# A change to a kernel

A Trainium2 kernel in Tile. Each change is traced through the code before it is run; then its result is given, and at the end why.

## The inputs

From the reference program:

~~~python
D_MODEL = 1024
BATCH = 1
SEQ = 256
DEPTH = 2
MLA_HEADS = 4
MLA_NOPE = 128
MLA_ROPE = 64
MLA_V = 128
MLA_Q_RANK = 384
MLA_KV_RANK = 256
ROPE_THETA = 10000.0
DIFF_HEADS = 4
DIFF_QK = 64
DIFF_V = 2 * DIFF_QK
MIX_WIDTH = MLA_HEADS * MLA_V + DIFF_HEADS * DIFF_V
IN_SIZES = (MLA_Q_RANK, MLA_KV_RANK, MLA_ROPE,
            DIFF_HEADS * 2 * DIFF_QK, DIFF_HEADS * 2 * DIFF_QK, DIFF_HEADS * DIFF_V)
IN_COLS = MLA_Q_RANK + MLA_KV_RANK + MLA_ROPE + 3 * DIFF_HEADS * 2 * DIFF_QK
NUM_BUCKETS = 32
MAX_DISTANCE = 128
D_FF_DENSE = 2816
N_EXPERTS = 8
TOP_K = 2
D_FF_EXPERT = 3584
N_DENSE = (DEPTH + 1) // 2
N_MOE = DEPTH // 2
DN_ALPHA = (2 * DEPTH) ** 0.25
DN_BETA = (8 * DEPTH) ** -0.25
BLOCK_Q = 128
kernel_name = "hybrid_mla_diffattn_deepnorm_moe"
_drawn_inputs = setup_inputs
def setup_inputs(seed: int = 0) -> dict:
    key = jax.random.key(seed)
    ks = jax.random.split(key, 24)
    def nrm(k, shape, scale):
        return jax.random.normal(k, shape, jnp.float32) * scale
    col_scale = jnp.concatenate([jnp.ones((IN_COLS - DIFF_HEADS * DIFF_V,), jnp.float32),
                                 jnp.full((DIFF_HEADS * DIFF_V,), DN_BETA, jnp.float32)])
    return {
        "x": nrm(ks[0], (BATCH, SEQ, D_MODEL), 1.0),
        "rel_bias": nrm(ks[1], (NUM_BUCKETS, DIFF_HEADS), 0.5),
        "w_in": nrm(ks[2], (DEPTH, D_MODEL, IN_COLS), D_MODEL ** -0.5) * col_scale,
        "mla_q_norm": 1.0 + nrm(ks[3], (DEPTH, MLA_Q_RANK), 0.02),
        "mla_kv_norm": 1.0 + nrm(ks[4], (DEPTH, MLA_KV_RANK), 0.02),
        "mla_w_uq": nrm(ks[5], (DEPTH, MLA_Q_RANK, MLA_HEADS * (MLA_NOPE + MLA_ROPE)), MLA_Q_RANK ** -0.5),
        "mla_w_uk": nrm(ks[6], (DEPTH, MLA_KV_RANK, MLA_HEADS * MLA_NOPE), MLA_KV_RANK ** -0.5),
        "mla_w_uv": nrm(ks[7], (DEPTH, MLA_KV_RANK, MLA_HEADS * MLA_V), MLA_KV_RANK ** -0.5 * DN_BETA),
        "diff_lambda": nrm(ks[8], (DEPTH, 4, DIFF_QK), 0.1),
        "diff_norm": 1.0 + nrm(ks[9], (DEPTH, DIFF_V), 0.02),
        "w_o": nrm(ks[10], (DEPTH, MIX_WIDTH, D_MODEL), MIX_WIDTH ** -0.5 * DN_BETA),
        "ln1_g": 1.0 + nrm(ks[11], (DEPTH, D_MODEL), 0.02),
        "ln1_b": nrm(ks[12], (DEPTH, D_MODEL), 0.02),
        "ln2_g": 1.0 + nrm(ks[13], (DEPTH, D_MODEL), 0.02),
        "ln2_b": nrm(ks[14], (DEPTH, D_MODEL), 0.02),
        "ffn_w_gate": nrm(ks[15], (N_DENSE, D_MODEL, D_FF_DENSE), D_MODEL ** -0.5 * DN_BETA),
        "ffn_w_up": nrm(ks[16], (N_DENSE, D_MODEL, D_FF_DENSE), D_MODEL ** -0.5 * DN_BETA),
        "ffn_w_down": nrm(ks[17], (N_DENSE, D_FF_DENSE, D_MODEL), D_FF_DENSE ** -0.5 * DN_BETA),
        "moe_router": nrm(ks[18], (N_MOE, D_MODEL, N_EXPERTS), D_MODEL ** -0.5),
        "moe_w_gate": nrm(ks[19], (N_MOE, N_EXPERTS, D_MODEL, D_FF_EXPERT), D_MODEL ** -0.5 * DN_BETA),
        "moe_w_up": nrm(ks[20], (N_MOE, N_EXPERTS, D_MODEL, D_FF_EXPERT), D_MODEL ** -0.5 * DN_BETA),
        "moe_w_down": nrm(ks[21], (N_MOE, N_EXPERTS, D_FF_EXPERT, D_MODEL), D_FF_EXPERT ** -0.5 * DN_BETA),
    }
def setup_inputs(seed=0):
    import zlib
    import numpy as np
    out = dict(_drawn_inputs(seed))
    spreads = {}
    factors = {'mla_q_norm': 8.0, 'mla_kv_norm': 8.0, 'diff_lambda': 4.604, 'diff_norm': 8.0}
    for name, (base, spread) in spreads.items():
        noise = np.random.default_rng([zlib.crc32(name.encode()), seed]).standard_normal(out[name].shape)
        drawn = base * np.exp(spread * noise) if base else spread * noise
        out[name] = __import__('jax').numpy.asarray(drawn.astype(out[name].dtype))
    for name, factor in factors.items():
        out[name] = (out[name] * factor).astype(out[name].dtype)
    return out
~~~

## The kernel

This version passes the check below. Parts that the changes do not touch are left out, as marked.

~~~python
import math
from contextlib import ExitStack, nullcontext
import numpy as np
import concourse.bass as bass
import concourse.bacc as bacc
import concourse.tile as tile
from concourse import mybir
from concourse.bass_utils import run_bass_kernel_spmd
from concourse.masks import make_identity
F32 = mybir.dt.float32
F32R = mybir.dt.float32r
BF16 = mybir.dt.bfloat16
I32 = mybir.dt.int32
AF = mybir.ActivationFunctionType
ALU = mybir.AluOpType
AX = mybir.AxisListType
PSUM = bass.MemoryType.PSUM
DRAM = bass.MemoryType.DRAM
P = 128
S = 256
D = 1024
KD = D // P
DEPTH = 2
HEADS = 4
NOPE, ROPE = 128, 64
QR, KVR = 384, 256
FF = 2816
E = 8
FE = 3584
RAW, RAW2 = 4, 2
ORDER = [3, 0, 1, 4, 5, 6, 7, 2]
BOUNDS = [32, 64, 96, 128, 160]
NBUCKET = 32
MAXDIST = 128
ALPHA = (2 * DEPTH) ** 0.25
NEG = -1.0e30
C_KV, C_KR, C_DQ, C_DK, C_DV = 384, 640, 704, 1216, 1728
_INS = ['x', 'rel_bias', 'w_in', 'mla_q_norm', 'mla_kv_norm', 'mla_w_uq', 'mla_w_uk', 'mla_w_uv',
# ... lines 39 to 57 left out
def bcast(ap, n=P):
    return bass.AP(tensor=ap.tensor, offset=ap.offset, ap=[[0, n]] + [list(d) for d in ap.ap])
class Route:
    def __init__(self, nc, a, pool, n_experts):
        self.nc, self.pool, self.n = nc, pool, n_experts
        gp, dve = nc.gpsimd, nc.vector
        self.rt = pool.tile([P, KD, E], F32, name="rt")
        self.rt_dram = a['moe_router'][0].rearrange("(k p) e -> p k e", p=P)
        self.iota = pool.tile([P, S], BF16, name="iota")
        gp.iota(self.iota, pattern=[[1, S]], base=0, channel_multiplier=0, allow_small_or_imprecise_dtypes=True)
        self.oh = pool.tile([P, 2, P], F32, name="oh")
    def fetch(self):
        self.nc.gpsimd.dma_start(self.rt, self.rt_dram)
    def logits(self, ps_pool, xT, ident, tmp):
        nc, gp, self.tmp = self.nc, self.nc.gpsimd, tmp
        dve, act, pe = nc.vector, nc.scalar, nc.tensor
        self.tri = tmp.tile([P, 2, P], BF16, name="tri")
# ... lines 75 to 77 left out
        self.low = tmp.tile([P, E, E], F32, name="low")
# ... lines 79 to 81 left out
        rh = tmp.tile([P, KD, E], F32R, name="rth")
        rl = tmp.tile([P, KD, E], F32R, name="rtl")
        act.activation(rh, self.rt, AF.Copy)
        dve.tensor_sub(rl, self.rt, rh.bitcast(F32))
        ps = ps_pool.tile([P, 512], F32, name="tr")
# ... lines 87 to 91 left out
        lt = tmp.tile([E, S], F32, name="lt")
        dve.tensor_copy(lt, ps[:E, :S])
        tp = ps_pool.tile([P, 512], F32, name="tr")
        for t in range(2):
            pe.transpose(tp[:, t * E:(t + 1) * E], lt[:, t * P:(t + 1) * P], ident[:E, :E])
        self.lg = tmp.tile([P, 2, E], F32, name="lg")
        dve.tensor_copy(self.lg.rearrange("p t e -> p (t e)"), tp[:, :2 * E])
    def choose(self):
        pool, dve, lg = self.pool, self.nc.vector, self.lg
        cmp = self.tmp.tile([P, 2, E, E], F32, name="cmp")
        eq = self.tmp.tile([P, 2, E, E], F32, name="eq")
        rank = self.tmp.tile([P, 2, E], F32, name="rank")
        self.maskf = pool.tile([P, 2, E], F32, name="maskf")
        self.maskb = pool.tile([P, 2, E], BF16, name="maskb")
# ... lines 106 to 116 left out
    def places(self, ps_pool):
        nc, pool, tri, maskb, lg = self.nc, self.pool, self.tri, self.maskb, self.lg
        dve, act, pe = nc.vector, nc.scalar, nc.tensor
        ps = ps_pool.tile([P, 512], F32, name="tr")
# ... lines 121 to 125 left out
        self.pos = pool.tile([P, 2, E], F32, name="pos")
        dve.tensor_copy(self.pos.rearrange("p t e -> p (t e)"), ps[:, :2 * E])
        kf = self.tmp.tile([P, E], F32, name="kf")
        self.kind = pool.tile([P, E], I32, name="kind")
# ... lines 130 to 134 left out
        nv = self.tmp.tile([P, 4], F32, name="nv")
        self.gate = gate = pool.tile([P, 2, E], F32, name="gate")
# ... lines 137 to 144 left out
    def kinds(self):
        return [self.nc.values_load(self.kind[0:1, e:e + 1], min_val=0, max_val=len(BOUNDS)) for e in range(self.n)]
def body(ctx, nc, tc, a, out, n_experts=E):
    sync, act, dve, pool, pe = nc.sync, nc.scalar, nc.vector, nc.gpsimd, nc.tensor
    const = ctx.enter_context(tc.tile_pool(name="const", bufs=1))
    raw = ctx.enter_context(tc.tile_pool(name="raw", bufs=RAW))
    dram = ctx.enter_context(tc.tile_pool(name="dram", bufs=1, space=DRAM))
    ident = const.tile([P, P], F32, name="ident")
    make_identity(nc, ident)
    neghalf = const.tile([P, 8], F32, name="neghalf")
    pool.memset(neghalf, -0.5)
    x_sb = const.tile([P, 2, D], F32, name="x_sb")
    def load(ap, src):
        sync.dma_start(ap, src)
        return ap
    def piece(src, parts=1):
        k, n = src.shape[1], src.shape[2]
        t = raw.tile([P, 4096], F32, name="piece")
        v = t[:, :k * n].rearrange("p (a b) -> p a b", b=n)
        for i in range(parts):
            ks = slice(i * k // parts, (i + 1) * k // parts)
            load(v[:, ks], src[:, ks])
        return v
    def rows(ap):
        return ap.rearrange("(k p) f -> p k f", p=P)
    ps_acc = ctx.enter_context(tc.tile_pool(name="ps_acc", bufs=4, space=PSUM))
    ps_mm = ctx.enter_context(tc.tile_pool(name="ps_mm", bufs=2, space=PSUM))
    ps_tr = ctx.enter_context(tc.tile_pool(name="ps_tr", bufs=2, space=PSUM))
    hd = const.tile([P, 2, 512], F32, name="hd")
    route = Route(nc, a, const, n_experts)
    attn = ExitStack()
    units = attn.enter_context(tc.tile_pool(name="units", bufs=1))
    pre = attn.enter_context(tc.tile_pool(name="pre", bufs=1))
    edge = ctx.enter_context(tc.tile_pool(name="edge", bufs=1, side="right"))
    with tc.tile_pool(name="split", bufs=4, side="right") as sp, \
            tc.tile_pool(name="work", bufs=1, side="right") as wk:
        for t in range(2):
            load(x_sb[:, t], a['x'][0, t * P:(t + 1) * P])
        rope = pre.tile([P, 2, 2, 32], F32, name="rope")
        buck = pre.tile([NBUCKET + 1, 2 * S], F32, name="cT0")
        relb = pre.tile([NBUCKET + 1, HEADS], F32, name="relb")
        lamp = pre.tile([P, DEPTH, 4, 64], F32, name="aT1")
        gq = pre.tile([P, DEPTH, 3], F32, name="gq")
        gkv = pre.tile([P, DEPTH, 2], F32, name="gkv")
        gd = pre.tile([P, DEPTH], F32, name="gd")
        bias = pre.tile([P, HEADS, S], F32, name="bias")
        mask = pre.tile([P, S], F32, name="mask")
        neglam = pre.tile([P, DEPTH], F32, name="neglam")
# ... lines 193 to 196 left out
        def small_operands():
            sync.dma_start(relb[:NBUCKET], a['rel_bias'])
            sync.dma_start(buck, a['c_bucket'])
            sync.dma_start(lamp, bcast(a['diff_lambda']))
            sync.dma_start(rope, a['c_rope'].rearrange("(t p) c d -> p t c d", p=P))
            with nc.allow_non_contiguous_dma(reason="a few hundred norm weights"):
                sync.dma_start(gq, a['mla_q_norm'].rearrange("l (k p) -> p l k", p=P))
                sync.dma_start(gkv, a['mla_kv_norm'].rearrange("l (k p) -> p l k", p=P))
                sync.dma_start(gd, a['diff_norm'].rearrange("l p -> p l"))
        def bias_tables():
            tabp = ps_tr.tile([P, 512], F32, name="tr")
            pe.matmul(tabp[:HEADS], relb, buck, start=True, stop=True)
            tab = pre.tile([HEADS, 2 * S], F32, name="cT1")
            dve.tensor_copy(tab, tabp[:HEADS])
            tabd = dram.tile([HEADS, 2 * S], F32, name="tabd")
            pool.dma_start(tabd, tab)
            shifted = pre.tile([P, HEADS, S], F32, name="aT0")
            pool.dma_start(shifted, bass.AP(tensor=tabd.tensor, offset=tabd.offset,
                                            ap=[[1, P], [2 * S, HEADS], [1, S]]))
            return shifted
        def bias_flipped(shifted):
            flip = pre.tile([P, P], F32, name="do")
# ... lines 219 to 221 left out
            for hp in range(2):
                fl = ps_tr.tile([P, 512], F32, name="tr")
# ... lines 224 to 226 left out
            lam = wk.tile([P, DEPTH, 2], F32, name="ss")
            lprod = pre.tile([P, DEPTH * 2, 64], F32, name="ropet")
# ... lines 229 to 238 left out
        def split_into(h, lo, src, after=None):
            hi = act.activation(h, src, AF.Copy)
            with tc.issue_after(after.ins) if after else nullcontext():
                return hi, dve.tensor_sub(lo, src, h.bitcast(F32))
        def split(src, after=None):
            k, n = src.shape[1], src.shape[2]
            h = sp.tile([P, 1024], F32R, name="wh")
            lo = sp.tile([P, 1024], F32R, name="wl")
            hv = h[:, :k * n].rearrange("p (a b) -> p a b", b=n)
            lv = lo[:, :k * n].rearrange("p (a b) -> p a b", b=n)
            split_into(hv, lv, src, after or (norm[-1] if norm else None))
            return hv, lv
        def edge_halves():
            e = edge.tile([P, 2048], F32, name="half")
            return e[:, :D], e[:, D:]
        def early_split(src, parts):
            pair = [p_.rearrange("p (a b) -> p a b", b=src.shape[2]).bitcast(F32R) for p_ in parts]
            split_into(*pair, src)
            return pair
        UNITS = ["qT", "kT", "v", "L0", "L1a", "L1b", "cq", "rk"]
        def unit(name):
            return units.tile([P, 1024], F32, name=name)
        def split_units(srcs):
            out_ = []
            for i, src in enumerate(srcs):
                pair = [unit(UNITS[2 * i + j])[:, :].rearrange("p (a b) -> p a b", b=src.shape[2]).bitcast(F32R)
                        for j in range(2)]
                split_into(*pair, src)
                out_.append(tuple(pair))
            return out_
        def mm3(ps, lt, rt, start, stop):
            pe.matmul(ps, lt[1], rt[0], start=start, stop=False)
            pe.matmul(ps, lt[0], rt[0], start=False, stop=False)
            pe.matmul(ps, lt[0], rt[1], start=False, stop=stop)
        def products(parts):
            for ps, lt, rt, start, stop in parts:
                pe.matmul(ps, lt[0], rt[0], start=start, stop=False)
                pe.matmul(ps, lt[0], rt[1], start=False, stop=False)
            for ps, lt, rt, start, stop in parts:
                pe.matmul(ps, lt[1], rt[0], start=False, stop=stop)
        def at(pair, *idx):
            return tuple(p[idx] for p in pair)
        ALL = slice(None)
        TS = [slice(t * P, (t + 1) * P) for t in range(2)]
        xT = [wk.tile([P, 2, KD, P], F32R, name=n) for n in ("xTh", "xTl")]
        mT = xT
        def to_xT(t, ps_pool=ps_tr, tag="tr"):
            for q in range(2):
                tp = ps_pool.tile([P, 512], F32, name=tag)
                for j in range(4):
                    k = 4 * q + j
                    pe.transpose(tp[:, j * P:(j + 1) * P], x_sb[:, t, k * P:(k + 1) * P], ident)
                last = split_into(*at(xT, ALL, t, slice(4 * q, 4 * q + 4)), tp.rearrange("p (k n) -> p k n", k=4))
            return last
        def power(dst, src, n):
            pool.tensor_tensor(dst, src, neghalf[:, :n], ALU.pow)
        def gain_bias(g, b, l):
            gt, bt = edge_halves()
            pool.dma_start(gt, bcast(a[g][l]))
            pool.dma_start(bt, bcast(a[b][l]))
            return gt, bt
        def layer_norm(t, gb, src):
            st = wk.tile([P, 2, 6], F32, name="st", bufs=2)
# ... lines 302 to 305 left out
            mv = wk.tile([P, 2], F32, name="mv", bufs=2)
            rs = wk.tile([P, 1], F32, name="rs", bufs=2)
# ... lines 308 to 316 left out
        def proj_T(pc, n, evac):
            for m in range(n):
                w = split(pc[:, :, m * P:(m + 1) * P])
                ps = ps_mm.tile([P, 512], F32, name="mm")
                for k in range(KD):
                    mm3(ps[:, :S], at(w, ALL, k), at(xT, ALL, ALL, k), k == 0, k == KD - 1)
                evac(m, ps[:, :S])
        def proj(pc, lT, kt, evac):
            ks, n = pc.shape[1], pc.shape[2]
            pss = [ps_acc.tile([P, 512], F32, name="acc") for _ in range(2)]
            for k0 in range(0, ks, 2):
                kn = min(2, ks - k0)
                w = split(pc[:, k0:k0 + kn])
                for k in range(k0, k0 + kn):
                    for t in range(2):
                        mm3(pss[t][:, :n], at(lT, ALL, t, kt + k), at(w, ALL, k - k0), k == 0, k == ks - 1)
            for t in range(2):
                evac(t, pss[t][:, :n])
        def bank(i):
            return ps_acc.tile([P, 512], F32, name="acc") if i // 2 % 2 else ps_mm.tile([P, 512], F32, name="mm")
        def copy_to(dst):
            return lambda i, ps: act.activation(dst[:, i], ps, AF.Copy)
        def out_proj(pss, lT, w, wk0, k, t, first, last):
            for hf in range(2):
                mm3(pss[t][hf], at(lT, ALL, t, k), at(w, ALL, wk0, slice(hf * 512, (hf + 1) * 512)), first, last)
        def mixer(l, begin):
# ... lines 343 to 348 left out
            pukv = raw.tile([P, 4096], F32, name="piece")
# ... lines 350 to 356 left out
            dv = pre.tile([P, 2, 512], F32, name="dv")
            slabs = [pdv[:, k:k + 2] for k in range(0, KD, 2)]
            ps = [ps_mm.tile([P, 512], F32, name="mm") for _ in range(2)]
            def values(t, k):
                return ps[t], at(xT, ALL, t, k), at(wdv[k // 2], ALL, k % 2), k == 0, k == KD - 1
# ... lines 362 to 378 left out
            cT = [pre.tile([P, 2, 5, P], F32, name=f"cT{j}").bitcast(F32R) for j in range(2)]
            cq = unit("cq")[:, :2 * QR].rearrange("p (t n) -> p t n", t=2)
            ck = pre.tile([P, 2, KVR], F32, name="ck")
            ss = wk.tile([P, 4], F32, name="ss")
# ... lines 383 to 385 left out
            def rotate(dst, src, t, n):
                c = rope[:, t, 0].unsqueeze(1).to_broadcast([P, n, 32])
                s = rope[:, t, 1].unsqueeze(1).to_broadcast([P, n, 32])
                tmp = pre.tile([P, 4, 2, 32], F32, name="ropet")
                sv = src.rearrange("p n (two d) -> p n two d", two=2)
                dv_ = dst.rearrange("p n (two d) -> p n two d", two=2)
                for hf in range(2):
                    dve.tensor_mul(dv_[:, :, hf], sv[:, :, hf], c)
                    dve.tensor_mul(tmp[:, :n, hf], sv[:, :, 1 - hf], s)
                dve.tensor_sub(dv_[:, :, 0], dv_[:, :, 0], tmp[:, :n, 0])
                dve.tensor_add(dv_[:, :, 1], dv_[:, :, 1], tmp[:, :n, 1])
            raw_c = [None] * 4
            def square_sum(i0, dst, n):
                def f(t, ps):
                    raw_c[i0 + t] = ps
                    act.activation(dst[:, t, :n], ps[:, :n], AF.Square, accum_out=ss[:, i0 + t:i0 + t + 1])
                return f
# ... lines 403 to 405 left out
            wuv = early_split(puv, [pre.tile([P, 1024], F32, name=f"aT{j}") for j in range(2)])
# ... lines 407 to 412 left out
            krr = pre.tile([P, 2, 2, 64], F32, name="qr")
            for t in range(2):
                dve.tensor_scalar(cq[:, t], raw_c[t], ss[:, t:t + 1], None, op0=ALU.mult)
                dve.tensor_scalar(ck[:, t, :KVR], raw_c[2 + t][:, :KVR], ss[:, 2 + t:3 + t], None, op0=ALU.mult)
                for j0, n, src, g in ((0, 3, cq, gq), (3, 2, ck, gkv)):
                    tp = ps_tr.tile([P, 512], F32, name="tr")
# ... lines 419 to 427 left out
                tp = ps_tr.tile([P, 512], F32, name="tr")
# ... lines 429 to 433 left out
            def transposed(src, dst, i):
                for kt in range(i + 1):
                    tp = ps_tr.tile([P, 512], F32, name="tr")
                    for h in range(HEADS):
                        pe.transpose(tp[:, h * P:(h + 1) * P], src[:, h, kt * P:(kt + 1) * P], ident)
                    act.activation(dst[kt][:, :, TS[i]], tp.rearrange("p (h n) -> p h n", h=HEADS), AF.Copy)
            def softmax(L):
                nm = wk.tile([P, 4], F32, name="nm", bufs=4)
                sm = wk.tile([P, 4], F32, name="sm", bufs=4)
                dve.tensor_reduce(nm, L, axis=AX.X, op=ALU.max, negate=True)
                for h in range(HEADS):
                    act.activation(L[:, h], L[:, h], AF.Exp, bias=nm[:, h:h + 1], accum_out=sm[:, h:h + 1])
                dve.reciprocal(sm, sm)
                return sm
            def query(h):
                w = split(puq[:, :, h * 192:h * 192 + P])
                ps = bank(h)
                for k in range(3):
                    mm3(ps[:, :S], at(w, ALL, k), at(cT, ALL, ALL, k), k == 0, k == 2)
                act.activation(qnT[:, h], ps[:, :S], AF.Copy)
            diff_L = []
            for i in range(2):
                kn = (i + 1) * P
                off = (1 - i) * P
                if i == 0:
                    L0 = unit("L0").rearrange("p (c h n) -> p c h n", c=2, h=HEADS)
                    L = [L0[:, c] for c in range(2)]
                else:
                    L = [unit(n).rearrange("p (h n) -> p h n", h=HEADS) for n in ("L1a", "L1b")]
# ... lines 463 to 493 left out
            wr = [sp.tile([P, 1024], F32R, name=n)[:, :768].rearrange("p (k h d) -> p k h d", k=3, h=HEADS)
# ... lines 495 to 498 left out
            for t in range(2):
                ps = ps_acc.tile([P, 512], F32, name="acc")
# ... lines 501 to 503 left out
                qr = pre.tile([P, HEADS, 64], F32, name="qr")
                rotate(qr, ps[:, :S].rearrange("p (h d) -> p h d", h=HEADS), t, HEADS)
                tp = ps_tr.tile([P, 512], F32, name="tr")
# ... lines 507 to 516 left out
            for t in range(2):
                ps = ps_acc.tile([P, 512], F32, name="acc")
# ... lines 519 to 521 left out
            aT = [pre.tile([P, HEADS, S], F32, name=f"aT{kt}") for kt in range(2)]
            for i in range(2):
                transposed(diff_L[i][0], aT, i)
                ps = ps_acc.tile([P, 512], F32, name="acc")
# ... lines 526 to 529 left out
                o = pre.tile([P, HEADS, P], F32, name="do")
                pv = ps.rearrange("p (h d) -> p h d", h=HEADS)
                sq = wk.tile([P, 4], F32, name="sq", bufs=2)
# ... lines 533 to 540 left out
                tp = ps_tr.tile([P, 512], F32, name="tr")
# ... lines 542 to 548 left out
            for i in range(2):
                kn = (i + 1) * P
                off = (1 - i) * P
                L = diff_L[i][1]
                pss = [ps_mm.tile([P, 512], F32, name="mm") for _ in range(2)]
# ... lines 554 to 561 left out
                for hh in range(2):
                    dve.scalar_tensor_tensor(
                        L.rearrange("p (hp hh) n -> p hh hp n", hh=2)[:, hh],
                        pss[hh].rearrange("p (h n) -> p h n", h=2)[:, :, :kn],
                        (NOPE + ROPE) ** -0.5, mask[:, off:off + kn].unsqueeze(1).to_broadcast([P, 2, kn]),
                        op0=ALU.mult, op1=ALU.add)
                sm = softmax(L)
                for h in range(HEADS):
                    dve.tensor_scalar(L[:, h], L[:, h], sm[:, h:h + 1], None, op0=ALU.mult)
                mla_L.append(L)
            gb = gain_bias('ln1_g', 'ln1_b', l)
            pss = [[ps_acc.tile([P, 512], F32, name="acc") for _ in range(2)] for _ in range(2)]
            def latent_values(i):
                ps = ps_mm.tile([P, 512], F32, name="mm")
                for h in range(HEADS):
                    hs = slice(h * P, (h + 1) * P)
                    for kt in range(i + 1):
                        pe.matmul(ps[:, hs], v[:, kt, hs], aT[kt][:, h, TS[i]], start=kt == 0, stop=kt == i)
                split_into(*at(mT, ALL, i, slice(0, 4)), ps.rearrange("p (h n) -> p h n", h=HEADS))
            for k in range(4):
                w = split(pwo[1][:, k:k + 1], first_scaled)
                for t in range(2):
                    out_proj(pss, mT, w, 0, 4 + k, t, k == 0, False)
                if k < 2:
                    transposed(mla_L[k], aT, k)
# ... lines 587 to 589 left out
            for t in range(2):
                for k in range(4):
                    out_proj(pss, mT, w[k], 0, k, t, False, k == 3)
            def finish(t):
                norm.append(layer_norm(t, gb, pss[t]))
                to_xT(t)
            return finish
        def dense_ffn(l, begin):
            gb = gain_bias('ln2_g', 'ln2_b', l)
            wg, wu, wd = rows(a['ffn_w_gate'][0]), rows(a['ffn_w_up'][0]), rows(a['ffn_w_down'][0])
            nf = FF // P
            chunks = [(0, 2)] + [(c0, 4) for c0 in range(2, nf, 4)]
            pss = None
            for c0, cn in chunks:
                cs = slice(c0 * P, (c0 + cn) * P)
                pc = [piece(w[:, :, cs]) for w in (wg, wu)]
                pd = piece(wd[:, c0:c0 + cn])
                hT = [pre.tile([P, 2, 4, P], F32, name=f"aT{j}").bitcast(F32R) for j in range(2)]
                if c0 == 0:
                    w = split_units([p_[:, k:k + 4] for p_ in pc for k in (0, 4)])
                    pst = [[p_.tile([P, 512], F32, name=n) for _ in range(2)] for p_, n in ((ps_mm, "mm"), (ps_acc, "acc"))]
                    for t in range(2):
                        begin(t)
                        ps = pst[t]
                        products([(ps[m][:, :S], at(xT, ALL, t, k), at(w[2 * m + k // 4], ALL, k % 4),
                                   k == 0, k == KD - 1) for m in range(2) for k in range(KD)])
                    for t in range(2):
                        ps = pst[t]
                        sg = wk.tile([P, S], F32, name="sg", bufs=2)
                        act.activation(sg, ps[0][:, :S], AF.Silu)
                        dve.tensor_mul(sg, sg, ps[1][:, :S])
                        tp = ps_tr.tile([P, 512], F32, name="tr")
                        for j in range(2):
                            pe.transpose(tp[:, j * P:(j + 1) * P], sg[:, j * P:(j + 1) * P], ident)
                        split_into(*at(hT, ALL, t, slice(0, 2)), tp[:, :S].rearrange("p (j n) -> p j n", j=2))
                    pss = [[ps_acc.tile([P, 512], F32, name="acc") for _ in range(2)] for _ in range(2)]
                else:
                    for j in range(cn):
                        ps = ps_mm.tile([P, 512], F32, name="mm")
                        for m in range(2):
                            w = split(pc[m][:, :, j * P:(j + 1) * P])
                            for k in range(KD):
                                mm3(ps[:, m * S:(m + 1) * S], at(w, ALL, k), at(xT, ALL, ALL, k), k == 0, k == KD - 1)
                        sg = wk.tile([P, S], F32, name="sg", bufs=2)
                        act.activation(sg, ps[:, :S], AF.Silu)
                        dve.tensor_mul(sg, sg, ps[:, S:])
                        split_into(*at(hT, ALL, ALL, j), sg.rearrange("p (t n) -> p t n", t=2))
                if c0 + cn < nf:
                    for j in range(cn):
                        w = split(pd[:, j:j + 1])
                        for t in range(2):
                            out_proj(pss, hT, w, 0, j, t, c0 + j == 0, False)
                else:
                    w = [split(pd[:, j:j + 1]) for j in range(cn)]
                    for t in range(2):
                        for j in range(cn):
                            out_proj(pss, hT, w[j], 0, j, t, False, j == cn - 1)
            def finish(t):
                norm.append(layer_norm(t, gb, pss[t]))
                to_xT(t)
            return finish
# ... lines 651 to 655 left out
        raw2 = ctx.enter_context(tc.tile_pool(name="raw2", bufs=RAW2))
        gate = ExitStack()
        units = gate.enter_context(tc.tile_pool(name="gate", bufs=1))
        tmp = gate.enter_context(tc.tile_pool(name="route", bufs=1))
        w0 = []
        for n in ('moe_w_gate', 'moe_w_up'):
            w0.append(piece(rows(a[n][0, ORDER[0]])[:, :, :512], 2))
        w0[0] = split_units([w0[0][:, k:k + 2] for k in range(0, KD, 2)])
        begin(0)
        w0[1] = [split(w0[1][:, k:k + 2]) for k in range(0, KD, 2)]
        def first_chunk(t, m):
            products([(ps[t][m], at(xT, ALL, t, k), at(w0[m][k // 2], ALL, k % 2), k == 0, k == KD - 1)
                      for k in range(KD)])
        def first_hidden(t):
            act.activation(hd[:, t], ps[t][0], AF.Silu)
            dve.tensor_mul(hd[:, t], hd[:, t], ps[t][1])
        ps = [[p_.tile([P, 512], F32, name=n) for _ in range(2)] for p_, n in ((ps_mm, "mm"), (ps_acc, "acc"))]
# ... lines 673 to 683 left out
        raw3 = ctx.enter_context(tc.tile_pool(name="raw3", bufs=2))
    moe(ctx, nc, tc, a, out, (raw, raw2, raw3, edge), x_sb, hd, route, ident, neghalf, (ps_acc, ps_mm, ps_tr), n_experts)
def moe(ctx, nc, tc, a, out, raws, x_sb, hd, route, ident, neghalf, psums, n_experts):
    sync, act, dve, pool, pe = nc.sync, nc.scalar, nc.vector, nc.gpsimd, nc.tensor
    ps_acc, ps_mm, ps_tr = psums
    sp = ctx.enter_context(tc.tile_pool(name="msplit", bufs=3))
    mc = ctx.enter_context(tc.tile_pool(name="mconst", bufs=1))
    wk = ctx.enter_context(tc.tile_pool(name="mwork", bufs=1))
    def split_into(h, lo, src):
        act.activation(h, src, AF.Copy)
        dve.tensor_sub(lo, src, h.bitcast(F32))
    acc = mc.tile([P, 2, D], F32, name="acc")
    iota, pos, gate = route.iota, route.pos, route.gate
    HS = [slice(0, 512), slice(512, D)]
    def bank(kind):
        p_, n = {"mm": (ps_mm, "mm"), "acc": (ps_acc, "acc"), "tr": (ps_tr, "tr")}[kind]
        return p_.tile([P, 512], F32, name=n)
    def widths(i):
        return [512, 1024, 1024, 1024] if i == 0 else [1024, 1024, 1024, 512]
    flow = []
    for i in range(n_experts):
        ws = widths(i)
        for c in range(len(ws) + 1):
            for m in range(3):
                cc = c if m < 2 else c - 1
                if 0 <= cc < len(ws) and not (i == 0 and cc == 0 and m < 2):
                    flow += [(i, cc, m, h) for h in range(ws[cc] // 256)]
    place = {u: q for q, u in enumerate(flow)}
    raw, raw2, raw3, edge = raws
    pieces = [pool_.tile([P, 4096], F32, name="piece") for pool_ in (raw, raw, raw2, raw2, raw, raw, raw3, raw3)]
    halves = [p_[:, n * 2048:(n + 1) * 2048] for p_ in pieces for n in range(2)] + [edge.tile([P, 2048], F32, name="half")]
    def view(u):
        i, c, m, h = u
        return halves[place[u] % len(halves)].rearrange("p (a b) -> p a b", b=widths(i)[c] if m < 2 else D)
    def fetch(q):
        if q >= len(flow):
            return
        i, c, m, h = u = flow[q]
        w = a[('moe_w_gate', 'moe_w_up', 'moe_w_down')[m]][0, ORDER[i]].rearrange("(k p) n -> p k n", p=P)
        width, off = widths(i)[c], sum(widths(i)[:c])
        v = view(u)
        k = v.shape[1]
        if m < 2:
            sync.dma_start(v, w[:, h * k:(h + 1) * k, off:off + width])
        elif width == 1024:
            w = a['moe_w_down'][0, ORDER[i]].rearrange("(b p j) n -> p b j n", p=P, j=2)
            sync.dma_start(v, w[:, off // 256 + h])
        else:
            k0 = off // P + h * k
            for p in range(2 if q + 1 == len(flow) else 1):
                n = k // 2 if q + 1 == len(flow) else k
                sync.dma_start(v[:, p * n:(p + 1) * n], w[:, k0 + p * n:k0 + (p + 1) * n])
    def done(u):
        fetch(place[u] + len(halves))
    latest = {}
    def picked(src, oh, j0, kind="tr"):
        tp = bank(kind)
        for j in range(4):
            for t in range(2):
                ins = pe.matmul(tp[:, j * P:(j + 1) * P], src[:, t, (j0 + j) * P:(j0 + j + 1) * P], oh[:, t],
                                  start=t == 0, stop=t == 1)
        latest["pick"] = ins
        return tp
    def four(tp):
        return tp.rearrange("p (k n) -> p k n", k=4)
    def onehot(dst, e, off, weight, n=P):
        for t in range(2):
            dve.tensor_scalar(dst[:, t].rearrange("p (g n) -> p g n", n=n),
                              iota[:, off:off + n].unsqueeze(1).to_broadcast([P, P // n, n]),
                              pos[:, t, e:e + 1], weight[:, t, e:e + 1], op0=ALU.is_equal, op1=ALU.mult)
    def shares(sc, e, off, n=P):
        onehot(oh, e, off, gate, n)
        places_of(sc)
    def places_of(sc):
        tp = bank("tr")
        for t in range(2):
            ins = pe.transpose(tp[:, t * P:(t + 1) * P], oh[:, t], ident)
        latest["sc"] = act.activation(sc, tp[:, :S], AF.Copy)
        return ins
    h_all = hd.rearrange("p a b -> p (a b)")
    def whole(tag, n=1024, pool_=wk):
        return pool_.tile([P, n], F32, name=tag)
    def part(tag, pool_=wk):
        return pool_.tile([P, 1024], F32R, name=tag)
    oh = route.oh
    backs = [mc.tile([P, S], F32, name=f"sc{n}") for n in range(2)]
    def scatter(sc, n, total, last=False):
        for t in range(2):
            for hf in range(2):
                pe.matmul(total[t][hf], sc[:n, t * P:(t + 1) * P], hd[:n, hf], start=False, stop=last)
    def bring(sc, e):
        pss = [[bank(k) for _ in range(2)] for k in ("tr", "acc")]
        for t in range(2):
            for hf in range(2):
                pe.matmul(pss[t][hf], sc[:, t * P:(t + 1) * P], hd[:, hf], start=True, stop=True)
        for t in range(2):
            for hf in range(2):
                o = acc[:, t, HS[hf]]
                dve.scalar_tensor_tensor(o, pss[t][hf], gate[:, t, e:e + 1], o, op0=ALU.mult, op1=ALU.add)
    def split(src):
        h, lo = part("wh", sp), part("wl", sp)
        n = src.shape[-1]
        split_into(h[:, :n], lo[:, :n], src)
        return h, lo
    def mm3(ps, lt, rt, start, stop):
        pe.matmul(ps, lt[1], rt[0], start=start, stop=False)
        pe.matmul(ps, lt[0], rt[0], start=False, stop=False)
        return pe.matmul(ps, lt[0], rt[1], start=False, stop=stop)
    class Part:
        def __init__(self, x, hT0, n, off, parts, kinds, sums):
            self.n, self.off, self.parts, self.kinds = n, off, parts, kinds
            self.g = P // n
            self.y = [bank("acc") for _ in range(sums)]
            self.blocks, self.hT0 = 0, hT0
            if parts:
                self.x, self.h, self.hT = None, h_all, [part("hT"), part("hTl")]
                if hT0 is not None:
                    split_into(*[t[:, :512] for t in self.hT], hT0)
            elif not off:
                self.x, self.h, self.hT = x, h_all, [whole("hT")]
            elif off < P:
                self.x, self.h, self.hT = x, whole("h2", 256), [whole("hT2", 256)]
            else:
                if n == P:
                    self.x, self.h, self.hT = whole("wh", pool_=sp), whole("wl", pool_=sp), [whole("wh", pool_=sp)]
                else:
                    self.x, self.h, self.hT = whole("x2", 256), whole("h2", 256), [whole("hT2", 256)]
        def tokens(self, k):
            if self.parts:
                return [t[:, k * P:(k + 1) * P] for t in self.x]
            if self.off == P:
                c0 = k * P if self.n == P else k % 2 * P + k // 2 * self.n
                return self.x[:, c0:c0 + self.n]
            return self.x[:, k * P + self.off:k * P + self.off + self.n]
        def products(self, m, v, k0):
            w = v.shape[2] // self.g
# ... lines 820 to 822 left out
            for k in range(k0, k0 + v.shape[1]):
                at = dict(start=k == 0, stop=k == KD - 1)
                if self.parts and k < 4 and self.x is None:
                    for j, ps in enumerate(self.ps):
                        pe.matmul(ps, xg[:, k * P:(k + 1) * P], v[:, k - k0, j * 512:(j + 1) * 512], **at)
                    continue
                if self.parts:
                    if self.x is None:
                        self.x = [part("xgh"), part("xgl")]
# ... lines 832 to 834 left out
                    for j, ps in enumerate(self.ps):
                        mm3(ps, self.tokens(k), [x[:, j * 512:(j + 1) * 512] for x in s], **at)
                    continue
                for j, ps in enumerate(self.ps):
                    for g in range(self.g):
                        pe.matmul(ps[g * self.n:(g + 1) * self.n, :b], self.tokens(k),
                                  v[:, k - k0, g * w + j * b:g * w + (j + 1) * b], **at)
        def active(self, m, width):
            w = width // self.g
            for j, ps in enumerate(self.ps):
                b = min(w, 512)
                h = self.h[:, j * 512:j * 512 + b]
                if m == 0:
                    act.activation(h, ps[:, :b], AF.Silu)
                else:
                    dve.tensor_mul(h, h, ps[:, :b])
        def into_hT(self, j0, tp):
            n = tp.shape[-1]
            if self.parts:
                split_into(*[x[:, j0:j0 + n] for x in self.hT], tp)
            else:
                act.activation(self.hT[0][:, j0:j0 + n], tp, AF.Copy)
        def turned(self, width):
            self.blocks = width // self.g // P
            for j0 in range(0, self.blocks, 4):
                tp, nb = bank("tr"), min(4, self.blocks - j0)
                for j in range(j0, j0 + nb):
                    b = j // 2 * 256 + j % 2
                    cols = slice(b, b + 255, 2) if width == 1024 else slice(j * P, (j + 1) * P)
                    pe.transpose(tp[:, (j - j0) * P:(j - j0 + 1) * P], self.h[:, cols], ident)
                self.into_hT(j0 * P, tp[:, :nb * P])
        def hidden(self, j):
            if self.blocks:
                c0 = j % self.blocks * P + j // self.blocks * self.n
            elif self.off == P:
                c0 = j * self.n
            elif not self.parts:
                return self.hT0[:, j * P + self.off:j * P + self.off + self.n]
            else:
                c0 = j * P
            x = [t[:, c0:c0 + self.n] for t in self.hT]
            return x if self.parts else x[0]
        def down(self, v, j0, first, last, cut=512):
            w = min(D // self.g, 512)
            for j in range(2):
                at = dict(start=first and j0 + j == 0, stop=last and j == 1)
                if self.parts:
                    s = split(v[:, j])
                    for hf in range(2):
                        latest["down"] = mm3(self.y[hf], self.hidden(j0 + j), [x[:, HS[hf]] for x in s], **at)
                    continue
                for i in range(D // w):
                    y, g, c = self.result(i)
                    for q in range(0, w, cut):
                        b = min(w, cut)
                        latest["down"] = pe.matmul(y[g * self.n:(g + 1) * self.n, c + q:c + q + b], self.hidden(j0 + j),
                                                   v[:, j, i * w + q:i * w + q + b], **at)
        def result(self, i):
            g = i % self.g
            return (self.y[i], 0, 0) if self.n == P else (self.y[g % len(self.y)], g, 0)
        def end(self):
            r0 = self.off % P
            to = hd.rearrange("p a b -> p (a b)")
            w = min(D // self.g, 512)
            for i in range(D // w):
                y, g, c = self.result(i)
                x = act if (i + bool(r0)) % 2 else dve
                copy = act.copy if x is act else dve.tensor_copy
                ins = copy(to[r0:r0 + self.n, i * w:(i + 1) * w], y[g * self.n:(g + 1) * self.n, c:c + w])
                if x is dve:
                    latest["end"] = ins
    A, ACC, TR = "mm", "acc", "tr"
    CLASSES = [[(32, 0, False, (A, A), 2)],
               [(64, 0, False, (A, A), 2)],
               [(64, 0, False, (A, A), 1), (32, 64, False, (ACC, ACC), 1)],
               [(P, 0, True, (A, ACC), 2)],
               [(P, 0, True, (A, A), 2), (32, P, False, (ACC, ACC), 1)],
               [(P, 0, True, (A, A), 2), (P, P, False, (TR, TR), 2)]]
    def pick(q, kind="tr"):
        (act.copy if q else dve.tensor_copy)(xg[:, q * 512:(q + 1) * 512], picked(x_sb, oh, 4 * q, kind))
    def pick_few(src, w, tmp, to):
        n = 32
        tp = bank("tr")
        for t in range(2):
            for g in range(4):
                pe.matmul(tp[g * n:(g + 1) * n, :w], oh[:, t, :n], src[:, t, g * w:(g + 1) * w],
                          start=t == 0, stop=t == 1)
        act.copy(tmp[:, :w], tp[:, :w])
        tp = bank("tr")
        for c in range(0, w, P):
            pe.transpose(tp[:, c:c + P], tmp[:, c:c + P], ident)
        act.copy(to, tp[:, :w])
    def scatter_few(sc, y):
        n = 32
        pss = [bank(k) for k in ("mm", "mm", "tr", "tr")]
        for t in range(2):
            for g, ps in enumerate(pss):
                gs = slice(g * n, (g + 1) * n)
                pe.matmul(ps[:, t * S:(t + 1) * S], sc[gs, t * P:(t + 1) * P], y[gs], start=True, stop=True)
        for g, ps in enumerate(pss):
            o = acc[:, :, g * S:(g + 1) * S]
            dve.tensor_add(o, o, ps.rearrange("p (t n) -> p t n", t=2))
    def bring_weighted(sc, n):
        for t in range(2):
            for hf in range(2):
                ps, o = bank("tr"), acc[:, t, HS[hf]]
                pe.matmul(ps, sc[:n, t * P:(t + 1) * P], hd[:n, hf], start=True, stop=True)
                dve.tensor_add(o, o, ps)
    def expert(i, cls, hT0, mine, sc2):
        e, ws = ORDER[i], widths(i)
        final = i + 1 == n_experts
        parts = [Part(xg, hT0, *p_) for p_ in CLASSES[cls]]
        beyond = [p_ for p_ in parts if p_.off == P]
        few = bool(beyond) and beyond[0].n < P
        def pick_beyond(p_):
            onehot(oh, e, P, route.maskf)
            if few:
                pick_few(x_sb, 256, p_.h, p_.x)
                if i == 0:
                    pick_few(hd, P, p_.h, p_.hT[0][:, :P])
                return
            for src, j0, to in ((x_sb, 0, p_.x[:, :512]), (x_sb, 4, p_.x[:, 512:]), (hd, 0, p_.hT[0][:, :512])):
                if src is x_sb or i == 0:
                    act.activation(to, picked(src, oh, j0), AF.Copy)
        to_pick = beyond[:]
        at_once = cls == 5
        step, turn = len(parts), parts[:]
        def by_turns(units, f):
            for u0 in range(0, len(units), step):
                for p_ in turn:
                    if p_ in to_pick:
                        to_pick.remove(p_)
                        pick_beyond(p_)
                    for u in units[u0:u0 + step]:
                        f(p_, u)
                turn.reverse()
                for u in units[u0:u0 + step]:
                    done(u)
        def down(c):
            n = ws[c] // 256
            cut = 256 if cls == 1 and c == 1 else 512
            by_turns([(i, c, 2, h) for h in range(n)], lambda p_, u: p_.down(
                view(u), 2 * u[3], c == 0, c + 1 == len(ws) and u[3] + 1 == n, cut))
        for c, width in enumerate(ws):
            if i == 0 and c == 0:
                continue
            for m in range(2):
                by_turns([(i, c, m, h) for h in range(width // 256)], lambda p_, u: p_.products(
                    m, view(u), u[3] * (KD * 256 // width)))
                if m == 0 and c > (i == 0) and not at_once:
                    for p_ in parts:
                        p_.turned(ws[c - 1])
                for p_ in turn[::-1]:
                    p_.active(m, width)
            if c:
                down(c - 1)
            if at_once and c + 1 < len(ws):
                for p_ in parts:
                    p_.turned(width)
        for p_ in parts:
            p_.turned(ws[-1])
        if i == 0:
            for t in range(2):
                act.activation(acc[:, t], x_sb[:, t], AF.Copy, scale=ALPHA)
        if beyond:
            shares(sc2, e, P, beyond[0].n)
        if not final:
            onehot(oh, ORDER[i + 1], 0, route.maskf)
        total = None
        if final:
            shares(mine, e, 0)
            total = [[bank(k) for hf in range(2)] for k in ("mm", "tr" if beyond else "acc")]
            for t in range(2):
                for hf in range(2):
                    pe.matmul(total[t][hf], ident, acc[:, t, HS[hf]], start=True, stop=False)
            free = halves[place[i, 2, 2, 0] % len(halves)]
            gb = [free[:, m * D:(m + 1) * D] for m in range(2)]
            for v, n in zip(gb, ('ln2_g', 'ln2_b')):
                sync.dma_start(v, bcast(a[n][1]))
        turn[:] = parts[::-1]
        down(len(ws) - 1)
        for p_ in beyond:
            if few and not final:
                act.copy(p_.h, p_.y[0][:, :S])
                scatter_few(sc2, p_.h)
            else:
                p_.end()
                if final:
                    scatter(sc2, p_.n, total)
                else:
                    bring_weighted(sc2, p_.n)
        used = sum(p_.n for p_ in parts if p_.off < P)
        for r0, r1 in ((32, 64), (64, P), (96, P)):
            if r0 >= used and not (r0 == 96 and used <= 64):
                pool.memset(hd[r0:r1], 0.0)
        for p_ in parts:
            if p_.off < P:
                p_.end()
        if final:
            scatter(mine, P, total, True)
            last_norm(total, gb)
            return
        with tc.issue_after(latest["down"].ins):
            turned = places_of(sc2)
        ahead(i + 1, (pe, turned), (act, latest["sc"]), (dve, latest["end"]))
    def last_norm(z, gb):
        o = out.rearrange("o (t p) d -> p (o t) d", p=P)
        sums = wk.tile([P, 8], F32, name="sums")
        for t in range(2):
            mv = wk.tile([P, 2], F32, name=f"mv{t}")
            rs = wk.tile([P, 1], F32, name=f"rs{t}")
            if t == 0:
                st = wk.tile([P, 2, 6], F32, name="st")
                for hf in range(2):
                    dve.bn_stats(st[:, hf], z[t][hf])
                dve.bn_aggr(mv, st)
                dve.tensor_scalar(mv[:, 1:2], mv[:, 1:2], 1e-5, None, op0=ALU.add)
            else:
                for hf in range(2):
                    act.activation(hd[:, hf], z[t][hf], AF.Copy, scale=-1.0 / (32 * D), accum_out=sums[:, hf:hf + 1])
                act.activation(sums[:, 2:3], sums[:, 0:1], AF.Identity, bias=sums[:, 1:2])
                act.activation(mv[:, 0:1], sums[:, 2:3], AF.Copy, scale=-32.0)
                for hf in range(2):
                    act.activation(hd[:, hf], z[t][hf], AF.Square, scale=1.0 / 32, bias=sums[:, 2:3],
                                   accum_out=sums[:, 4 + hf:5 + hf])
                pool.tensor_tensor(mv[:, 1:2], sums[:, 4:5], sums[:, 5:6], ALU.add)
                pool.tensor_scalar(mv[:, 1:2], mv[:, 1:2], 1e-5, None, op0=ALU.add)
            pool.tensor_tensor(rs, mv[:, 1:2], neghalf[:, :1], ALU.pow)
            for hf in range(2):
                v = acc[:, t, HS[hf]]
                dve.scalar_tensor_tensor(v, z[t][hf], mv[:, 0:1], gb[0][:, HS[hf]], op0=ALU.subtract, op1=ALU.mult)
                dve.scalar_tensor_tensor(v, v, rs, gb[1][:, HS[hf]], op0=ALU.mult, op1=ALU.add)
                sync.dma_start(o[:, t, HS[hf]], v)
    for q in range(len(halves)):
        fetch(q)
    kinds = route.kinds()
    xg = mc.tile([P, 1024], F32, name="xg")
    def ahead(i, *behind):
        for x, ins in behind:
            with tc.issue_after(ins.ins):
                tc.switch_hint({x.engine: kinds[ORDER[i]]}, len(CLASSES), f"expert{i}")
    for i, e in enumerate(ORDER):
        hT0 = None
        if i == 0:
# ... lines 1079 to 1084 left out
        else:
            for q in range(2):
                pick(q, "mm")
            bring(backs[(i - 1) % 2], ORDER[i - 1])
        for cls in tc.Switch(kinds[e], len(CLASSES), f"expert{i}"):
            expert(i, cls, hT0, backs[i % 2], backs[(i + 1) % 2])
def kernel(**inputs):
    nc = bacc.Bacc("TRN2", target_bir_lowering=False, num_devices=1)
    arrays, aps = {}, {}
    given = {name: np.ascontiguousarray(inputs[name]) for name in _INS}
    for name, v in {**given, **constants()}.items():
        arrays[f"in_{name}_dram"] = v
        aps[name] = nc.dram_tensor(f"in_{name}_dram", v.shape, mybir.dt.from_np(v.dtype), kind="ExternalInput").ap()
    out = nc.dram_tensor("out_0_dram", (1, S, D), F32, kind="ExternalOutput").ap()
    with tile.TileContext(nc) as tc, ExitStack() as ctx:
        body(ctx, nc, tc, aps, out)
    r = run_bass_kernel_spmd(nc, [arrays], core_ids=[0])
    return r.results[0]["out_0_dram"]
~~~

## The check

Each version is built for the chip and then run in the instruction-level simulator with its race detector on. The run must end, and the outputs must be finite and agree with the reference within bounds. A version can fail by a data race, a semaphore race, a deadlock, NaN or inf, wrong values, a read of memory that it has not written, or a refusal by the build. The simulator fills memory that was never written with NaN and refuses most reads of bytes that still belong to an earlier tile. Tile gives a tile its slot at its first write; tiles of one tag take their slots in the order in which the code first writes them, while other ready work may be reordered; a deadlock over slots is found when the kernel is built.

## Change 1, to the kernel above

~~~diff
--- before.py
+++ after.py
@@ -880,8 +880,9 @@
                 at = dict(start=first and j0 + j == 0, stop=last and j == 1)
                 if self.parts:
                     s = split(v[:, j])
-                    for hf in range(2):
-                        latest["down"] = mm3(self.y[hf], self.hidden(j0 + j), [x[:, HS[hf]] for x in s], **at)
+                    for q in range(0, D, cut):
+                        latest["down"] = mm3(self.y[q // 512][:, q % 512:q % 512 + cut], self.hidden(j0 + j),
+                                             [x[:, q:q + cut] for x in s], **at)
                     continue
                 for i in range(D // w):
                     y, g, c = self.result(i)
@@ -944,6 +945,9 @@
         e, ws = ORDER[i], widths(i)
         final = i + 1 == n_experts
         parts = [Part(xg, hT0, *p_) for p_ in CLASSES[cls]]
+        grouped = final and parts[0].n == 32
+        if grouped:
+            parts[0].y = parts[0].y[:1]
         beyond = [p_ for p_ in parts if p_.off == P]
         few = bool(beyond) and beyond[0].n < P
         def pick_beyond(p_):
@@ -972,9 +976,9 @@
                     done(u)
         def down(c):
             n = ws[c] // 256
-            cut = 256 if cls == 1 and c == 1 else 512
+            cut = 256 if c == 1 and cls in ((1, 3, 5) if i else (1, 4)) else 512
             by_turns([(i, c, 2, h) for h in range(n)], lambda p_, u: p_.down(
-                view(u), 2 * u[3], c == 0, c + 1 == len(ws) and u[3] + 1 == n, cut))
+                view(u), 2 * u[3], c == 0, c + 1 == len(ws) and u[3] + 1 == n, 512 if p_.off else cut))
         for c, width in enumerate(ws):
             if i == 0 and c == 0:
                 continue
@@ -1002,7 +1006,7 @@
             onehot(oh, ORDER[i + 1], 0, route.maskf)
         total = None
         if final:
-            shares(mine, e, 0)
+            shares(mine, e, 0, 32 if grouped else P)
             total = [[bank(k) for hf in range(2)] for k in ("mm", "tr" if beyond else "acc")]
             for t in range(2):
                 for hf in range(2):
@@ -1023,6 +1027,19 @@
                     scatter(sc2, p_.n, total)
                 else:
                     bring_weighted(sc2, p_.n)
+        if grouped:
+            y = whole("h2", 256)
+            dve.tensor_copy(y[:, :P], parts[0].y[0][:, :P])
+            act.copy(y[:, P:], parts[0].y[0][:, P:S])
+            for r in range(2):
+                for t in range(2):
+                    for hf in range(2):
+                        g = 2 * hf + (r + t) % 2
+                        gs = slice(g * 32, (g + 1) * 32)
+                        pe.matmul(total[t][hf][:, g % 2 * S:(g % 2 + 1) * S], mine[gs, t * P:(t + 1) * P], y[gs],
+                                  start=False, stop=r == 1)
+            last_norm(total, gb)
+            return
         used = sum(p_.n for p_ in parts if p_.off < P)
         for r0, r1 in ((32, 64), (64, P), (96, P)):
             if r0 >= used and not (r0 == 96 and used <= 64):
@@ -1063,7 +1080,7 @@
             for hf in range(2):
                 v = acc[:, t, HS[hf]]
                 dve.scalar_tensor_tensor(v, z[t][hf], mv[:, 0:1], gb[0][:, HS[hf]], op0=ALU.subtract, op1=ALU.mult)
-                dve.scalar_tensor_tensor(v, v, rs, gb[1][:, HS[hf]], op0=ALU.mult, op1=ALU.add)
+                (dve if t else pool).scalar_tensor_tensor(v, v, rs, gb[1][:, HS[hf]], op0=ALU.mult, op1=ALU.add)
                 sync.dma_start(o[:, t, HS[hf]], v)
     for q in range(len(halves)):
         fetch(q)
~~~

### Trace

1. The diff, hunk by hunk.
 - `Part.down`, `self.parts` branch: the two `hf` products become a loop `q in range(0, D, cut)` over `self.y[q // 512]`, columns `q % 512` up to `+cut`, with operand columns `q:q + cut`.
 - `expert`: `grouped` is set for the last expert when `parts[0].n == 32`, and `parts[0].y` shrinks to one "acc" bank.
 - `down(c)`: `cut` is 256 at `c == 1` for other classes, and parts with `off` get 512.
 - `shares(mine, e, 0, 32 if grouped else P)`: four copies of a 32-wide one-hot in `oh`, then in `mine`.
 - A grouped tail: tag "h2" in `wk`, two copies out of PSUM, eight K=32 matmuls into `total`, then `last_norm` and return.
 - `last_norm`: for t = 0 the second `scalar_tensor_tensor` moves to GpSimd.

2. The `q` loop. With cut 512, q = 0 and 512 give banks `y[0]` and `y[1]`, columns 0:512, the old work. With cut 256, q = 0, 256, 512, 768 give y[0] 0:256, y[0] 256:512, y[1] 0:256, y[1] 256:512. The operand `x[:, q:q+256]` comes from `split`, 1024 wide. All parts-mode entries have `sums` 2, so `y[1]` exists. Could a second `start` clear the first half's bits in the same bank? `start=first and j0 + j == 0` needs `c == 0`, and cut 256 needs `c == 1`; all four calls have start False. The bits of all 512 columns were set in chunk 0, so each call adds. `last` needs `c + 1 == len(ws)`, c = 3. The sums are the same.

3. The cut selection. For i = 0 the classes are (1, 4), otherwise (1, 3, 5). The class 1 part has g = 2, w = 512 and goes through the old inner loop with q = 0, 256, as before. In class 4 the part with off = P gets 512, so `b = min(256, 512)` = 256 as before. The class 5 second part is n = P, w = 512, also cut 512. No part has an uncovered column.

4. The single bank. Class 0 is `(32, 0, False, (A, A), 2)`, so `grouped` holds only there with i = 7. In `down`, w = min(1024 // 4, 512) = 256 and D // w = 4. `result(i)` gives g = i and `self.y[g % 1]`, so every group lands in y[0], rows g*32 to g*32+32, columns 0:256. Four groups open at once with start=True in one bank: does one clear another? The Trainium skill's PSUM page says the zero region is the bank times the written 32-partition quadrants, and that groups in different quadrants are independent. Each g is exactly one quadrant, and on the first trip each clears only its own. Class 2's second part already has this shape with `sums` 1. The hidden operand has K = 128, so these are column tiles of one row span, which may share a bank.

5. The dropped tile `y[1]` is created but never written. A slot is given at first write, so it takes none. "acc" has 4 slots: y[0] plus `total`'s two make 3. No cycle over slots arises. No printed line reads the dropped tile.

6. `shares` with n = 32. `onehot` builds [P, 4, 32] from `iota[:, 0:32]` broadcast, compared with `pos` and multiplied by `gate`. After `places_of`, `mine[g*32 + s, token]` is the gate where pos equals s, for every g. Positions at or above 32 would be lost, but class 0 means the expert has at most 32 tokens by BOUNDS[0]; the lines computing `kind` and `pos` are left out. `shares(sc2, e, P, 32)` already uses the same form with `scatter_few`. `mine` [P, S] is wholly written before its read.

7. The copies. `whole("h2", 256)` is F32 [P, 256], the same tag and size as class 2's, in a bufs=1 pool; class 0 has no other h2 tile, since its part uses `h_all`. DVE copies columns 0:128 and ScalarE 128:256, both from bank y[0]. Could the two readers collide in the bank? The Trainium skill says reads against reads on one bank and quadrant do collide. But both are accesses to one tile, and Tile orders any same-bank pair of two engines within a tensor. All 128 rows and 256 columns were written (step 4), so no unwritten byte is read.

8. The index of the eight matmuls. y[g*32+s, c] is output column g*256 + c. `g = 2 * hf + (r + t) % 2`, target columns `g % 2 * S`, so the absolute column is hf*512 + (g%2)*256 = g*256: right. t = 0: r = 0 takes g 0 and 2, r = 1 takes g 1 and 3. t = 1: r = 0 takes 1 and 3, r = 1 takes 0 and 2. Every (t, g) occurs once. `total` was opened by `pe.matmul(total[t][hf], ident, ..., start=True, stop=False)` over 512 columns, so start=False adds everywhere.

9. Stop flags: half of each bank has its last write with stop=False. The skill states that `last_mm` has no observable effect, so values are whole; whether a builder check looks at it is not printed.

10. Row tiles. K = 32 at partitions g*32 means row tile g, and each `total` bank receives two different ones. The skill warns that writes from different row tiles into one bank and quadrant may collide. Order: g0 to B00, g2 to B01, g1 to B10, g3 to B11, g1 to B00, g3 to B01, g0 to B10, g2 to B11. Is g1 to B00 able to overlap g0 to B00? It uses the same row group as g1 to B10, which was issued after g0 to B00, and it cannot stream until that one has. The skill says matmuls start and complete in program order with equal sizes here, so g0 to B00 has ended its streaming by about then. The same holds for B01 (behind g3 to B11), B10 (g0 to B10 needs row group 0; g1 to B10 is issued two slots before g1 to B00, which starts only after it has streamed) and B11. The column ranges are also disjoint, so no bytes conflict. Nothing but queue order and row-group use separates them; it is a residual risk rather than a shown fault.

11. The early return skips `pool.memset(hd...)`, `end` and `scatter(mine, P, total, True)`. Nothing afterwards reads hd before `last_norm` overwrites `hd[:, hf]`. `beyond` is empty in class 0, so no pending sum is missed. `gb` and `total` are set because `final` holds.

12. GpSimd `scalar_tensor_tensor(v, v, rs, gb...)`: v is in `acc`, rs in `wk`, gb in a raw half, all SBUF; the PSUM operand `z` stays with DVE in the first op. `rs` is written by GpSimd and v comes from DVE, and both are read through Tile's wait. The in-place form matches the old one. The Trainium skill does not say whether this opcode is refused on GpSimd; the neighbouring `pool.tensor_tensor` and `pool.tensor_scalar` are accepted.

13. Weighing: the arithmetic, banks, bits and slots all close. The riskiest new access is the K=32 write of a second row tile into a `total` bank, held apart by `(r + t) % 2` and the shared row group; next come the GpSimd operand form and the never-written tile. The forecast is that the version passes.

Verdict before the run: it passes the check (chance of passing: 80 in 100).

### Result

The version was refused by the build.

~~~text
ValueError: I-41980: Engine Pool is invalid for TensorScalarPtr instruction. Must be DVE. A scalar_tensor_tensor runs only on the Vector engine (DVE), and the compiler refuses the program. Use nc.vector.scalar_tensor_tensor
  line 685, in body: moe(ctx, nc, tc, a, out, (raw, raw2, raw3, edge), x_sb, hd, route, ident, neghalf, (ps_acc, ps_mm, ps_tr), n_experts)
  line 1107, in moe: expert(i, cls, hT0, backs[i % 2], backs[(i + 1) % 2])
  line 1041, in expert: last_norm(total, gb)
  line 1083, in last_norm: (dve if t else pool).scalar_tensor_tensor(v, v, rs, gb[1][:, HS[hf]], op0=ALU.mult, op1=ALU.add)
~~~

## Trying a fix

The build refuses `scalar_tensor_tensor` on Pool: it is a TensorScalarPtr instruction that must be on DVE. The message's line 1083 is the second normalisation operation, where the change wrote `(dve if t else pool)`. At t = 0 that picks Pool. Line 1041, the grouped tail's `last_norm(total, gb)`, merely reaches it first; the last expert's other classes call the same function. Step 12 left this opcode question open. A repair has to compute `v * rs + gb[1]` on Pool without that instruction for t = 0, and keep the DVE form for t = 1. Two `pool.tensor_tensor` calls do so, with `rs` broadcast along the columns, the instruction that already computes `rs` there. A Pool `tensor_scalar` taking `rs` as pointer might meet the same refusal.

~~~diff
--- before.py
+++ after.py
@@ -1081,5 +1081,9 @@
                 v = acc[:, t, HS[hf]]
                 dve.scalar_tensor_tensor(v, z[t][hf], mv[:, 0:1], gb[0][:, HS[hf]], op0=ALU.subtract, op1=ALU.mult)
-                (dve if t else pool).scalar_tensor_tensor(v, v, rs, gb[1][:, HS[hf]], op0=ALU.mult, op1=ALU.add)
+                if t:
+                    dve.scalar_tensor_tensor(v, v, rs, gb[1][:, HS[hf]], op0=ALU.mult, op1=ALU.add)
+                else:
+                    pool.tensor_tensor(v, v, rs[:, 0:1].to_broadcast([P, 512]), ALU.mult)
+                    pool.tensor_tensor(v, v, gb[1][:, HS[hf]], ALU.add)
                 sync.dma_start(o[:, t, HS[hf]], v)
     for q in range(len(halves)):
~~~

Pool now gets only `tensor_tensor` with mult and add, all operands in SBUF on the same 128 partitions, and no new tile. The arithmetic matches the refused form. New risks are the zero-step operand of `rs` on Pool and one more Pool instruction per half. Hidden behind the refusal may be a complaint about the grouped K = 32 matmuls from two row tiles sharing a `total` bank, or their stop flags. A pass is likely. Chance of passing: 83 in 100.

The patched version failed with a data race.

~~~text
PsumBankConflict: PSUM bank conflict (core 0): PE WRITE(mm_41933) and the earlier PE WRITE(mm_41933) both use PSUM bank 4, partitions 0-31, and nothing orders them: the earlier instruction is PE instruction #6705 and engine PE is only synchronized with PE instructions through #6704. PSUM collision: two Tensor Engine matmuls from different row tiles (stationary operands at SBUF partitions 0 and 32, tiling mode 32x128) write the same PSUM bank quadrant (partitions 0-127 and 0-127) without ordering. The PE array runs different row tiles of one tiling mode concurrently; on trn2 this is NRT error 1004 (PSUM_COLLISION) at 4 or more fp32 columns per matmul and silently wrong sums at 1-2 columns. Order the two with a semaphore wait, or put them on different banks. (neuron-cc's scheduler fences such pairs, in a pass concourse does not run; Tile serializes the accesses to each PSUM bank.)
[cut]
~~~

### A second try, on top of the first

The first try stands as far as the run shows: the refusal is gone, and a fault it hid now shows. Two matmuls from row tiles 0 and 32 write one "mm" bank, bank 4, unordered. The change's grouped tail brings this about: into `total[0][0]`, an "mm" tile, goes g = 0 from `mine[0:32]`, and at r = 1 g = 1 from `mine[32:64]`. PE is synchronized only through #6704, the earlier write being #6705. Step 10 named the hazard but trusted issue order; `(r + t) % 2` is no wait. All four `total` banks have the same slip. A repair must give each group its own bank. `scatter_few` does so, adding each to `acc`; `last_norm` can then read `acc`, and the grouped tail needs no `total`. The message's end is cut.

~~~diff
--- before.py
+++ after.py
@@ -1008,8 +1008,9 @@
         if final:
             shares(mine, e, 0, 32 if grouped else P)
-            total = [[bank(k) for hf in range(2)] for k in ("mm", "tr" if beyond else "acc")]
-            for t in range(2):
-                for hf in range(2):
-                    pe.matmul(total[t][hf], ident, acc[:, t, HS[hf]], start=True, stop=False)
+            if not grouped:
+                total = [[bank(k) for hf in range(2)] for k in ("mm", "tr" if beyond else "acc")]
+                for t in range(2):
+                    for hf in range(2):
+                        pe.matmul(total[t][hf], ident, acc[:, t, HS[hf]], start=True, stop=False)
             free = halves[place[i, 2, 2, 0] % len(halves)]
             gb = [free[:, m * D:(m + 1) * D] for m in range(2)]
@@ -1032,12 +1033,6 @@
             dve.tensor_copy(y[:, :P], parts[0].y[0][:, :P])
             act.copy(y[:, P:], parts[0].y[0][:, P:S])
-            for r in range(2):
-                for t in range(2):
-                    for hf in range(2):
-                        g = 2 * hf + (r + t) % 2
-                        gs = slice(g * 32, (g + 1) * 32)
-                        pe.matmul(total[t][hf][:, g % 2 * S:(g % 2 + 1) * S], mine[gs, t * P:(t + 1) * P], y[gs],
-                                  start=False, stop=r == 1)
-            last_norm(total, gb)
+            scatter_few(mine, y)
+            last_norm([[acc[:, t, hs] for hs in HS] for t in range(2)], gb)
             return
         used = sum(p_.n for p_ in parts if p_.off < P)
~~~

Each of the four banks, two "mm" and two "tr", now sees one row tile only, and `start=True` for the second token half harms no sum. Group g adds 256 columns at g * 256 of `acc`, which already holds the scaled input and earlier experts. No more slots are needed than the pools have. New risks are `last_norm` reading and overwriting `acc` in place, which Tile orders, and a further fault in the Pool operations. A pass is likely. Chance of passing: 87 in 100.

The patched version passed the check.

The run confirms that separate banks end the collision, and the build accepts both Pool operations; nothing was run on a chip. The patch cures both faults. It gives up the accumulation in `total` for four DVE adds into `acc`, and keeps the eight K = 32 matmuls. "A repair must give each group its own bank" is false: a semaphore wait between the two writes would also do. The first try's "A repair has to compute `v * rs + gb[1]` on Pool" is false too: leaving that operation on DVE for both values of t would also end the refusal.

## Why change 1 failed

The deciding rule is the message's own: "A scalar_tensor_tensor runs only on the Vector engine (DVE)". Neither the operands nor the order matter. `v`, `rs` and `gb` all lie in SBUF, so the ban on GpSimd reading PSUM is not involved. Before the change both values of t used DVE, and Pool had only other operations in `last_norm`.

The refusal hid a second fault, in the grouped tail. Row tiles of one tiling mode run concurrently in the PE array, and two of them must not write one PSUM bank and quadrant at once. The Trainium skill's PSUM page leaves that ordering to software, and Tile adds nothing to queue order between two TensorE accesses to a bank within one tensor. Disjoint columns do not help. Before the change, the last expert of class 0 added its result to `total` by `scatter(mine, P, total, True)`, whose matmuls all span 128 rows, so no second row tile existed.

On a chip. The build refuses this version, so no program exists and nothing reaches a chip.

On a chip. The build refuses this version, so no program exists and nothing reaches a chip.

The trace in hindsight. Step 12 went wrong. It raised whether the opcode is allowed on GpSimd and then leaned on the neighbouring `pool.tensor_tensor` and `pool.tensor_scalar`, which are accepted. Acceptance of other operations proves nothing about this one. Every `scalar_tensor_tensor` in the printed original is on `dve`, and this hunk alone moved one; that should have kept the question open and high in the ranking.

Step 10 was also too kind. Its "has ended its streaming by about then" is an estimate, while row tiles of one tiling mode that share a bank and quadrant need an order that software supplies. The first try left those matmuls as they were, and its run failed on them. Step 13 carried both errors on: it said that the banks close and that `(r + t) % 2` and the shared row group hold the writes apart, and it forecast a pass.

To carry over. When a change moves an instruction to another engine, check that this very operation is legal there, apart from where its operands lie; other operations accepted on that engine are no evidence. If nothing printed settles it, leave it as an open build risk. When matmuls of different row tiles of one tiling mode write one PSUM bank and quadrant, look for a wait between them; issue order and disjoint columns are not one.
